# Two-layer attention, gating and feed-forward trunk with Winograd block products

A Trainium2 kernel in Tile, and a series of changes to it. Each change is traced through the code, then its result is given.

The kernel runs `DEPTH` = 2 layers over 256 tokens, streaming weights through `gen` tiles, splitting the projection and feed-forward weights into a high and a low F32R part, and summing three matmuls per product of these in PSUM. The projections use `plain_block`; the feed-forward uses `unit`, which, besides plain products, forms seven Winograd products of 2 × 2 blocks, with token halves as the rows of A and two weight matrices or column blocks as the columns of B. In `unit`, `early` and `p1` to `p7` build the weight sums, all but `U["e"]` in place, and `r1` to `r7` multiply them by the forms that `make_forms` derives from `xg`, collecting results in the banks "1", "X", "Y" and "Z". Attention, norms, transposes and form building are generator jobs that `run_jobs` interleaves with the matmuls, guided by a cost model and by leases on PSUM and temporary tiles. Tracked dependences between tile accesses supply the semaphores, and the 22 slots of `gen` are shared by raw weights, split weights and operands.

## The inputs

The reference program's inputs, by name, type and shape:

~~~text
x: float32 [1, 256, 2048]
mix_norm: float32 [2, 2048]
w_in: float32 [2, 2048, 7168]
a_ln_g: float32 [2, 8, 128]
a_ln_b: float32 [2, 8, 128]
a_w_s: float32 [2, 8, 128, 128]
a_b_s: float32 [2, 8, 128]
q_norm: float32 [2, 128]
k_norm: float32 [2, 128]
a_out_norm: float32 [2, 1024]
b_out_norm: float32 [2, 1024]
w_out: float32 [2, 2048, 2048]
ffn_norm: float32 [2, 2048]
w_gate: float32 [2, 2048, 5632]
w_up: float32 [2, 2048, 5632]
w_down: float32 [2, 5632, 2048]
~~~

## The kernel

This version passes the check below.

~~~python
from contextlib import ExitStack
import concourse.bass as bass
import concourse.tile as tile
from concourse import mybir
from concourse._compat import with_exitstack
from concourse.masks import make_identity
F32 = mybir.dt.float32
F32R = mybir.dt.float32r
BF16 = mybir.dt.bfloat16
ACTF = mybir.ActivationFunctionType
ALU = mybir.AluOpType
P = 128
D = 2048
SEQ = 256
NT = SEQ // P
DEPTH = 2
KD = D // P
NG = 8
NH = 8
HH = 4
W = 512
D_FF = 5632
NFF = D_FF // W
KFF = D_FF // P
A_WIDTH = 1024
DIL = ((128, 1), (512, 4), (2048, 16))
NQ = len(DIL)
EPS = 1e-6
BIG = 1e30
KC = 4
HK = 2
S_GU = 4
FORMS = ("11", "22", "S1", "S3", "S2", "12", "S4")
SLOTS = 22
PLAIN_RAW, PLAIN_RING = 3, 4
UNIT_RAW, UNIT_RING = 5, 6
CHUNKS = ((4, 4), (4, 4), (3, 2))
MM_NS = 227
FFN_LIMIT = 30000
H_NS = 4000
MARGIN_NS = 800
BACKLOG_NS = 4000
UNIT_NS = 3000
UNITS = 3
WARM = 9
X_NS = 3000
START_NS = 6000
class Queues:
    def __init__(self):
        self.pe = 0.0
        self.at = {"act": 0.0, "dve": 0.0, "pool": 0.0}
        self.chain = 0.0
    def spend(self, engine, ns):
        start = max(self.at[engine], self.chain, self.pe)
        self.at[engine] = start + ns
        self.chain = start + ns + 90
    def spend_pe(self, ns):
        self.pe = max(self.pe, self.chain) + ns
        self.chain = self.pe + 90
    def backlog(self):
        return max(self.at["act"], self.at["dve"]) - self.pe
class Engine:
    def __init__(self, queues, engine, name, cost):
        self._q, self._e, self._name, self._cost = queues, engine, name, cost
    def __getattr__(self, op):
        f = getattr(self._e, op)
        def call(**kw):
            n = 1
            for d in kw["out"].shape[1:]:
                n *= d
            self._q.spend(self._name, self._cost(op, n, kw))
            return f(**kw)
        return call
def act_cost(op, n, kw):
    return 150 + 0.84 * n + (0 if isinstance(kw.get("scale", 1.0), float) else 90)
def dve_cost(op, n, kw):
    if op == "bn_stats":
        n = 128
    return 120 + n * (0.52 if op == "tensor_scalar" else 1.05)
def pool_cost(op, n, kw):
    return 1000
class Lease:
    def __init__(self, q, n):
        self.q, self.free = q, [0.0] * n
    def can(self, n):
        return sum(f <= self.q.pe for f in self.free) >= n
    def take(self, n=1):
        if not self.can(n):
            yield lambda: self.can(n)
        self.free.sort()
        del self.free[:n]
    def give(self, n=1):
        self.free += [self.q.chain] * n
class Raw:
    def __init__(self, srcs, cap):
        self.srcs, self.cap, self.tile = srcs, cap, None
class Item:
    def __init__(self, slots, cap, prep, run):
        self.slots, self.cap, self.prep, self.run = slots, cap, prep, run
@with_exitstack
def trunk_kernel(ctx: ExitStack, tc: tile.TileContext, aps: dict):
    nc = tc.nc
    PSUM = bass.MemoryType.PSUM
    q = Queues()
    act = Engine(q, nc.scalar, "act", act_cost)
    dve = Engine(q, nc.vector, "dve", dve_cost)
    pool = Engine(q, nc.gpsimd, "pool", pool_cost)
    t2_lease = Lease(q, 2)
    rot_lease = Lease(q, 1)
    sd_lease = Lease(q, 2)
    sc_lease = Lease(q, 1)
    unit_lease = Lease(q, UNITS)
    mm_lease = Lease(q, 4)
    const = ctx.enter_context(tc.tile_pool(name="const", bufs=1))
    gen = ctx.enter_context(tc.tile_pool(name="gen", bufs=SLOTS))
    tmp = ctx.enter_context(tc.tile_pool(name="tmp", bufs=2))
    st_p = ctx.enter_context(tc.tile_pool(name="st_p", bufs=32))
    mm_p = ctx.enter_context(tc.tile_pool(name="mm_p", bufs=4, space=PSUM))
    sc_p = ctx.enter_context(tc.tile_pool(name="sc_p", bufs=1, space=PSUM))
    sd_p = ctx.enter_context(tc.tile_pool(name="sd_p", bufs=2, space=PSUM))
    def slot(shape, dtype, name):
        return gen.tile(list(shape), dtype, tag="g", name=name)
    def t2(name, shape=(P, W), dtype=F32):
        return tmp.tile(list(shape), dtype, tag="t2", name=name)
    def stat(name, shape):
        return st_p.tile(list(shape), F32, tag="st", name=name)
    def side(name, shape=(P, 2, SEQ)):
        return sd_p.tile(list(shape), F32, tag="sd", name=name)
    ident = const.tile([P, P], F32, name="ident")
    mhalf = const.tile([P, 16], F32, name="mhalf")
    junk = const.tile([P, W], BF16, name="junk")
    masks = const.tile([P, NQ, P + SEQ], BF16, name="masks")
    mixg = const.tile([P, DEPTH, KD], F32, name="mixg")
    ffng = const.tile([P, DEPTH, KD], F32, name="ffng")
    aog = const.tile([P, DEPTH, NG], F32, name="aog")
    bog = const.tile([P, DEPTH, NH], F32, name="bog")
    bs = const.tile([P, DEPTH, NG], F32, name="bs")
    xs = [const.tile([P, D], F32, name=f"xs{t}") for t in range(NT)]
    def rsqrt(out, in_, scale, n):
        flat = 1
        for d in n:
            flat *= d
        s = stat("rsq", [P, *n])
        e = mhalf[:, :flat]
        if len(n) == 2:
            e = e.rearrange("p (a b) -> p a b", a=n[0])
        dve.tensor_scalar(out=s, in0=in_, scalar1=scale, scalar2=EPS, op0=ALU.mult, op1=ALU.add)
        pool.tensor_tensor(out=out, in0=s, in1=e, op=ALU.pow)
    def pause(ns):
        q.chain = max(q.chain, q.pe) + ns
        yield
    class Job:
        def __init__(self, steps, limit):
            self.steps = steps
            self.limit = limit
            self.t = q.pe
            self.when = None
        def step(self):
            saved, q.chain = q.chain, self.t
            try:
                self.when = next(self.steps)
            except StopIteration:
                jobs.remove(self)
            self.t, q.chain = q.chain, saved
    jobs = []
    def add(steps, limit=BACKLOG_NS):
        jobs.append(Job(steps, limit))
        jobs.sort(key=lambda job: -job.limit)
    def run_jobs(extra=0):
        for job in list(jobs):
            if job.t + MARGIN_NS <= q.pe and (job.when is None or job.when()):
                if q.backlog() <= job.limit + extra:
                    job.step()
    def drain(ready):
        stuck = 0
        while not ready():
            assert stuck < 2000, "operand is never made"
            stuck += 1
            q.pe += 100
            run_jobs(1000)
    def split_scaled(hi, lo, src, g):
        act.activation(out=hi, in_=src, func=ACTF.Copy, scale=g)
        dve.scalar_tensor_tensor(
            out=lo, in0=src, scalar=g, in1=hi.bitcast(F32), op0=ALU.mult, op1=ALU.subtract)
    def transpose_pair(src_of, c0, name):
        tp = side(name)
        for i in range(2):
            for t in range(NT):
                q.spend_pe(108)
                nc.tensor.transpose(
                    out=tp[:, i, t * P:(t + 1) * P], in_=src_of(t)[:, (c0 + i) * P:(c0 + i + 1) * P],
                    identity=ident)
        return tp
    def quad_T(src_of, put, g_of, name, free=lambda: None):
        yield from sd_lease.take(2)
        both = slot([P, 2, 4, SEQ], F32R, name)
        hi, lo = both[:, 0], both[:, 1]
        tps = [transpose_pair(src_of, 2 * pr, name + "p") for pr in range(2)]
        free()
        yield
        for pr in range(2):
            tp = tps[pr]
            if g_of is None:
                sl = slice(2 * pr, 2 * pr + 2)
                act.activation(out=hi[:, sl, :], in_=tp, func=ACTF.Copy)
                dve.tensor_tensor(
                    out=lo[:, sl, :], in0=tp, in1=hi[:, sl, :].bitcast(F32), op=ALU.subtract)
            else:
                for i in range(2):
                    k = 2 * pr + i
                    split_scaled(hi[:, k, :], lo[:, k, :], tp[:, i, :], g_of(k))
            sd_lease.give()
            if pr == 0:
                yield
        put(hi, lo)
    class Layer:
        pass
    layers = [Layer() for _ in range(DEPTH)]
    for l, L in enumerate(layers):
        L.l = l
        L.xT = {}
        L.fT = {}
        L.aT = {}
        L.bT = {}
        L.hT = {}
        L.kv = {}
        L.kvt = {}
        L.tab_ready = False
    def operand(table):
        def get(kt, t):
            drain(lambda: kt // 4 in table)
            hi, lo = table[kt // 4]
            sl = slice(t * P, (t + 1) * P)
            return hi[:, kt % 4, sl], lo[:, kt % 4, sl]
        return get
    def row_scale(ssq, n, width, name):
        r = const.tile([P, NT], F32, name=name)
        s = stat("rs", [P, NT])
        dve.tensor_reduce(out=s, in_=ssq, axis=mybir.AxisListType.X, op=ALU.add)
        rsqrt(r, s, 1.0 / width, (NT,))
        return r
    def layer_consts(L):
        l = L.l
        yield from pause(9000)
        yield from t2_lease.take(2)
        tabs = slot([P, 2, 4 * SEQ], F32, "tab")
        L.tab = tabs[:, 0, :].rearrange("p (a b t d) -> p a b t d", a=2, b=2, t=NT)
        cs = tabs[:, 1, :2 * NT * P].rearrange("p (j t d) -> p j t d", j=2, t=NT)
        nc.sync.dma_start(out=cs, in_=aps["cs"])
        g = [t2("gn", (P, 2, P)) for _ in range(2)]
        for i, nm in enumerate(("k_norm", "q_norm")):
            nc.sync.dma_start(out=g[i], in_=aps[nm][l].partition_broadcast(P))
        yield from pause(6000)
        for i in range(2):
            for j in range(2):
                for t in range(NT):
                    dve.scalar_tensor_tensor(
                        out=L.tab[:, j, i, t, :], in0=cs[:, j, t, :],
                        scalar=1.0 if i == 0 else -(P ** -0.5), in1=g[i][:, j, :],
                        op0=ALU.mult, op1=ALU.mult)
            t2_lease.give()
            yield
        L.tab_ready = True
        yield from pause(50000)
        ln = slot([P, 2, A_WIDTH], F32, "ln")
        L.lng, L.lnb = ln[:, 0, :], ln[:, 1, :]
        L.wsT = tabs[:, 1, :].rearrange("p (g d) -> p g d", g=NG)
        nc.sync.dma_start(out=L.lng, in_=aps["a_ln_g"][l].partition_broadcast(P))
        nc.sync.dma_start(out=L.lnb, in_=aps["a_ln_b"][l].partition_broadcast(P))
        nc.sync.dma_start(out=L.wsT, in_=aps["a_w_s"][l])
        yield from pause(9000)
        pool.affine_select(
            out=L.wsT, in_=L.wsT, pattern=[[0, NG], [1, P]], compare_op=ALU.is_ge, fill=0.0,
            base=0, channel_multiplier=-1)
    def qk_done(L, pair, first):
        def job(Z):
            yield lambda: hasattr(L, "r")
            ssq = stat("qss", [P, NT, HH])
            for t in range(NT):
                for h in range(HH):
                    act.activation(
                        out=junk[:, :P], in_=Z[t][:, h * P:(h + 1) * P], func=ACTF.Square,
                        scale=L.r[:, t:t + 1], accum_out=ssq[:, t, h:h + 1])
                yield
            f = stat("qf", [P, NT, HH])
            rsqrt(f, ssq, 1.0 / P, (NT, HH))
            yield lambda: L.tab_ready
            yield from rot_lease.take()
            rot = slot([P, 4, W], F32, "rot")
            f2 = stat("qf2", [P, NT, HH])
            for t in range(NT):
                dve.tensor_scalar(
                    out=f2[:, t, :], in0=f[:, t, :], scalar1=L.r[:, t:t + 1], scalar2=None,
                    op0=ALU.mult)
            ro = []
            pns = []
            for t in range(NT):
                pn = rot[:, t, :].rearrange("p (h d) -> p h d", h=HH)
                dve.tensor_tensor(
                    out=pn, in0=Z[t].rearrange("p (h d) -> p h d", h=HH),
                    in1=f2[:, t, :].unsqueeze(2).to_broadcast([P, HH, P]), op=ALU.mult)
                pns.append(pn)
                yield
            mm_lease.give(2)
            for t in range(NT):
                pn = pns[t]
                o = rot[:, NT + t, :].rearrange("p (h d) -> p h d", h=HH)
                A, B = (L.tab[:, j, 0 if first else 1:2, t, :] for j in range(2))
                hf = P // 2
                def each(tab):
                    n = tab.shape[2]
                    return tab.unsqueeze(2).to_broadcast([P, tab.shape[1], HH // tab.shape[1], n])
                def heads(a):
                    return a.rearrange("p (c h) d -> p c h d", c=A.shape[1])
                for a, b in ((0, hf), (hf, 0)):
                    dve.tensor_tensor(
                        out=heads(o[:, :, a:a + hf]), in0=heads(pn[:, :, b:b + hf]),
                        in1=each(B[:, :, a:a + hf]), op=ALU.mult)
                yield
                dve.tensor_tensor(
                    out=heads(pn), in0=heads(pn), in1=each(A), op=ALU.mult)
                dve.tensor_tensor(out=o, in0=o, in1=pn, op=ALU.add)
                ro.append(o.rearrange("p h d -> p (h d)"))
                yield
            yield from sd_lease.take(2)
            if pair not in L.kvt:
                L.kvt[pair] = slot([P, 2, HH, SEQ], F32, "qkT")
            dst = L.kvt[pair][:, 0 if first else 1]
            tps = [transpose_pair(lambda t: ro[t], 2 * pr, "qkp") for pr in range(2)]
            rot_lease.give()
            yield
            for pr in range(2):
                act.activation(out=dst[:, 2 * pr:2 * pr + 2, :], in_=tps[pr], func=ACTF.Copy)
                sd_lease.give()
            if first:
                L.kv[pair, "k"], L.kv[pair, 0] = dst[:, 0:2], dst[:, 2:4]
            else:
                L.kv[pair, 1], L.kv[pair, 2] = dst[:, 0:2], dst[:, 2:4]
        return job
    def v_done(L, half):
        def job(Z):
            vb = slot([P, 2, NT, W], F32, "vb")
            v, b_out = vb[:, 0], vb[:, 1]
            for t in range(NT):
                act.activation(out=v[:, t, :], in_=Z[t], func=ACTF.Copy, scale=L.r[:, t:t + 1])
            mm_lease.give(2)
            left = [HH * NT]
            for pair in (2 * half, 2 * half + 1):
                yield lambda: all((pair, w) in L.kv for w in ("k", 0, 1, 2))
                for h in range(2):
                    for t in range(NT):
                        yield from unit_lease.take()
                        yield from sc_lease.take()
                        add(attn_unit(L, pair, h, t, v, b_out, left), UNIT_NS)
                        yield
            yield lambda: not left[0]
            for t in range(NT):
                act.activation(
                    out=junk, in_=b_out[:, t, :], func=ACTF.Square,
                    accum_out=L.bss[:, t, half:half + 1])
            yield
            if half == 1:
                L.r_b = row_scale(L.bss, 2, 1024, f"rb{L.l}")
            yield from quad_T(
                lambda t: b_out[:, t, :], lambda hi, lo: L.bT.__setitem__(half, (hi, lo)),
                lambda k: bog[:, L.l, half * HH + k:half * HH + k + 1], "bT")
        return job
    def attn_unit(L, pair, h, t, v, b_out, left):
        n = (t + 1) * P
        kT = L.kv[pair, "k"]
        c0 = (pair % 2 * 2 + h) * P
        sp = slot([P, 2, NQ + 1, n], F32, "sp")
        s, p = sp[:, 0], sp[:, 1]
        ps = s[:, NQ, :]
        pT = p[:, NQ, :].rearrange("p (c k) -> p c k", k=P)
        sc = sc_p.tile([P, 2 * W], F32, tag="sc", name="sc")
        sc = sc[:, :NQ * SEQ].rearrange("p (g k) -> p g k", g=NQ)
        for g in range(NQ):
            q.spend_pe(1.67 * n)
            nc.tensor.matmul(
                out=sc[:, g, :n], lhsT=L.kv[pair, g][:, h, t * P:(t + 1) * P], rhs=kT[:, h, :n],
                start=True, stop=True)
        yield
        m = stat("m", [P, 1])
        moff = 0 if t == 0 else P
        dve.tensor_tensor_reduce(
            out=s[:, :NQ, :], in0=sc[:, :, :n], in1=masks[:, :, moff:moff + n], scale=1.0,
            scalar=3.0e38, op0=ALU.add, op1=ALU.min, accum_out=m)
        sc_lease.give()
        lsum = stat("l", [P, 1])
        act.activation(
            out=p[:, :NQ, :], in_=s[:, :NQ, :], func=ACTF.Exp, scale=-1.0, bias=m, accum_out=lsum)
        yield
        dve.tensor_tensor(out=ps, in0=p[:, 0, :], in1=p[:, 1, :], op=ALU.add)
        dve.tensor_tensor(out=ps, in0=ps, in1=p[:, 2, :], op=ALU.add)
        rl = stat("rl", [P, 1])
        dve.reciprocal(out=rl, in_=lsum)
        yield
        yield from sd_lease.take()
        tp = side("pT", (P, t + 1, P))
        for c in range(t + 1):
            q.spend_pe(108)
            nc.tensor.transpose(out=tp[:, c, :], in_=ps[:, c * P:(c + 1) * P], identity=ident)
        yield
        act.activation(out=pT, in_=tp, func=ACTF.Copy)
        sd_lease.give()
        yield
        yield from sd_lease.take()
        o = side("o", (P, P))
        for c in range(t + 1):
            q.spend_pe(214)
            nc.tensor.matmul(
                out=o, lhsT=pT[:, c, :], rhs=v[:, c, c0:c0 + P], start=c == 0, stop=c == t)
        yield
        act.activation(
            out=b_out[:, t, c0:c0 + P], in_=o, func=ACTF.Copy, scale=rl)
        sd_lease.give()
        unit_lease.give()
        left[0] -= 1
    def gv_done(L, blk):
        def job(Z):
            yield from t2_lease.take(2)
            if blk == 0:
                L.vh = slot([P, 2, NT, HH, P], F32, "vh")
            vh = L.vh[:, blk]
            vg = []
            for t in range(NT):
                a = t2("vg")
                act.activation(out=a, in_=Z[t], func=ACTF.Gelu, scale=L.r[:, t:t + 1])
                vg.append(a)
            mm_lease.give(2)
            yield
            mv = stat("mv", [P, NT, HH, 2])
            for t in range(NT):
                for g in range(HH):
                    bst = stat("bst", [P, 6])
                    dve.bn_stats(out=bst, in_=vg[t][:, g * P:(g + 1) * P])
                    dve.bn_aggr(out=mv[:, t, g, :], in_=bst)
                yield
            rstd = stat("rstd", [P, NT, HH])
            rsqrt(rstd, mv[:, :, :, 1], 1.0, (NT, HH))
            yield
            for t in range(NT):
                for g in range(HH):
                    dve.tensor_scalar(
                        out=vh[:, t, g, :], in0=vg[t][:, g * P:(g + 1) * P],
                        scalar1=mv[:, t, g, 0:1], scalar2=rstd[:, t, g:g + 1],
                        op0=ALU.subtract, op1=ALU.mult)
                t2_lease.give()
                yield
                flat = vh[:, t, :, :].rearrange("p h d -> p (h d)")
                sl = slice(blk * W, (blk + 1) * W)
                dve.tensor_tensor(out=flat, in0=flat, in1=L.lng[:, sl], op=ALU.mult)
                dve.tensor_tensor(out=flat, in0=flat, in1=L.lnb[:, sl], op=ALU.add)
                yield
            L.kv["vh", blk] = vh
        return job
    def gu_done(L, blk):
        def job(Z):
            uo = slot([P, 2, NT, HH, P], F32, "uo")
            ug, ao = uo[:, 0], uo[:, 1]
            for t in range(NT):
                act.activation(
                    out=ug[:, t, :, :].rearrange("p h d -> p (h d)"), in_=Z[t], func=ACTF.Gelu,
                    scale=L.r[:, t:t + 1])
            mm_lease.give(2)
            yield lambda: ("vh", blk) in L.kv
            vh = L.kv["vh", blk]
            yield from sd_lease.take(2)
            gts = [side("gt", (P, 2, NT, P)) for pr in range(2)]
            for g in range(HH):
                q.spend_pe(427)
                nc.tensor.matmul(
                    out=gts[g // 2][:, g % 2, :, :], lhsT=L.wsT[:, blk * HH + g, :],
                    rhs=vh[:, :, g, :], start=True, stop=True)
            yield
            for g in range(HH):
                dve.scalar_tensor_tensor(
                    out=ao[:, :, g, :], in0=gts[g // 2][:, g % 2, :, :],
                    scalar=bs[:, L.l, blk * HH + g:blk * HH + g + 1], in1=ug[:, :, g, :],
                    op0=ALU.add, op1=ALU.mult)
                if g % 2:
                    sd_lease.give()
            yield
            rows = [ao[:, t, :, :].rearrange("p h d -> p (h d)") for t in range(NT)]
            for t in range(NT):
                act.activation(
                    out=junk, in_=rows[t], func=ACTF.Square, accum_out=L.ass[:, t, blk:blk + 1])
            yield from quad_T(
                lambda t: rows[t], lambda hi, lo: L.aT.__setitem__(blk, (hi, lo)),
                lambda k: aog[:, L.l, blk * HH + k:blk * HH + k + 1], "aT")
            if blk == 1:
                L.r_a = row_scale(L.ass, 2, 1024, f"ra{L.l}")
        return job
    class Forms:
        def __init__(self, halves, s):
            self.halves, self.s, self.ready = halves, s, set()
        def at(self, f):
            h = self.halves[FORMS.index(f)]
            return h[:, 0, :self.s, :], h[:, 1, :self.s, :]
        def get(self, f, k):
            drain(lambda: f in self.ready)
            hi, lo = self.at(f)
            return hi[:, k, :], lo[:, k, :]
    def form_halves(n, name):
        tiles = [slot([P, 2, 2, 4, P], F32R, name) for _ in range(n // 2)]
        return [t[:, h] for t in tiles for h in range(2)]
    def raw_T(src_of, dst, g_of, name, free=lambda: None):
        yield from sd_lease.take(2)
        tps = [transpose_pair(src_of, 2 * pr, name) for pr in range(2)]
        free()
        yield
        for pr in range(2):
            if g_of is None:
                act.activation(out=dst[:, 2 * pr:2 * pr + 2, :], in_=tps[pr], func=ACTF.Copy)
            else:
                for i in range(2):
                    k = 2 * pr + i
                    act.activation(
                        out=dst[:, k, :], in_=tps[pr][:, i, :], func=ACTF.Copy, scale=g_of(k))
            sd_lease.give()
            yield
    def make_forms(F, xg):
        def quarter(t, h):
            return xg[:, h, :F.s, t * P:(t + 1) * P]
        a11, a12, a21, a22 = quarter(0, 0), quarter(0, 1), quarter(1, 0), quarter(1, 1)
        def split(f, src):
            hi, lo = F.at(f)
            act.activation(out=hi, in_=src, func=ACTF.Copy)
            dve.tensor_tensor(out=lo, in0=src, in1=hi.bitcast(F32), op=ALU.subtract)
            F.ready.add(f)
        split("11", a11)
        split("22", a22)
        dve.tensor_tensor(out=a22, in0=a21, in1=a22, op=ALU.add)
        dve.tensor_tensor(out=a21, in0=a11, in1=a21, op=ALU.subtract)
        yield
        split("S1", a22)
        split("12", a12)
        dve.tensor_tensor(out=a11, in0=a22, in1=a11, op=ALU.subtract)
        dve.tensor_tensor(out=a12, in0=a12, in1=a11, op=ALU.subtract)
        yield
        split("S2", a11)
        split("S3", a21)
        split("S4", a12)
    def x_columns(j, ssq, put, g_of, scale_done):
        cols = slice(j * W, (j + 1) * W)
        for t in range(NT):
            act.activation(
                out=junk, in_=xs[t][:, cols], func=ACTF.Square, accum_out=ssq[:, t, j:j + 1])
        yield from put(j, lambda t: xs[t][:, cols], lambda k: g_of(4 * j + k))
        if j == D // W - 1:
            scale_done()
    def put_plain(table, name):
        def put(j, src_of, g_of):
            yield from quad_T(src_of, lambda hi, lo: table.__setitem__(j, (hi, lo)), g_of, name)
        return put
    def put_f(L):
        plain = put_plain(L.fT, "fT")
        def put(j, src_of, g_of):
            if j >= 2:
                yield from plain(j, src_of, g_of)
                return
            if j == 0:
                L.xg = slot([P, 2, 4, SEQ], F32, "xg")
            yield from raw_T(src_of, L.xg[:, j], g_of, "fTp")
            if j == 1:
                L.f_halves = form_halves(8, "fF")
                L.fF = Forms(L.f_halves, S_GU)
                yield from make_forms(L.fF, L.xg)
        return put
    def wout_done(L, j, part):
        def job(Z):
            yield lambda: hasattr(L, "r_" + part)
            cols = slice(j * W, (j + 1) * W)
            r = L.r_a if part == "a" else L.r_b
            for t in range(NT):
                dve.scalar_tensor_tensor(
                    out=xs[t][:, cols], in0=Z[t], scalar=r[:, t:t + 1], in1=xs[t][:, cols],
                    op0=ALU.mult, op1=ALU.add)
            mm_lease.give(2)
            yield
            if part == "a":
                def scale_done():
                    L.r2 = row_scale(L.fss, 4, D, f"r2{L.l}")
                yield from x_columns(j, L.fss, put_f(L), lambda k: ffng[:, L.l, k:k + 1], scale_done)
        return job
    class Chunk:
        def __init__(self, L, j0, n, s):
            self.L, self.j0, self.n, self.s = L, j0, n, s
            self.table, self.F, self.xg = {}, None, None
        def put_h(self, j, src_of, free):
            i = j - self.j0
            if i >= 2:
                yield from quad_T(
                    src_of, lambda hi, lo: self.table.__setitem__(i, (hi, lo)), None, "hT", free)
                return
            if i == 0:
                self.xg = slot([P, 2, 4, SEQ], F32, "xg")
            yield from raw_T(src_of, self.xg[:, i], None, "hTp", free)
            if i == 1:
                s = self.s
                if s < 4:
                    both = slot([P, 2, 2, 4 - s, SEQ], F32R, "hR")
                    rest = self.xg[:, :, s:, :]
                    for h in range(2):
                        act.activation(out=both[:, 0, h], in_=rest[:, h], func=ACTF.Copy)
                        dve.tensor_tensor(
                            out=both[:, 1, h], in0=rest[:, h], in1=both[:, 0, h].bitcast(F32),
                            op=ALU.subtract)
                    yield
                    flat = both.rearrange("p a h k t -> p a (h k) t")
                    self.table["r"] = (flat[:, 0], flat[:, 1])
                F = Forms(form_halves(6, "hF") + [self.L.f_halves[7]], s)
                self.F = F
                yield from make_forms(F, self.xg)
        def form(self, f, k):
            drain(lambda: self.F is not None)
            return self.F.get(f, k)
    def from_table(table, key, k):
        def get(t):
            drain(lambda: key in table)
            hi, lo = table[key]
            return hi[:, k, t * P:(t + 1) * P], lo[:, k, t * P:(t + 1) * P]
        return get
    def gu_bank(L, j, chunk):
        s = {}
        def done(n, t, bank):
            if n == 0:
                yield lambda: hasattr(L, "r2")
                yield from t2_lease.take(1)
                s[t] = t2("s")
                act.activation(out=s[t], in_=bank, func=ACTF.Silu, scale=L.r2[:, t:t + 1])
                mm_lease.give()
                return
            yield lambda: t in s
            dve.scalar_tensor_tensor(
                out=s[t], in0=bank, scalar=L.r2[:, t:t + 1], in1=s[t], op0=ALU.mult, op1=ALU.mult)
            mm_lease.give()
            s["n"] = s.get("n", 0) + 1
            if s["n"] < NT:
                return
            yield from pause(H_NS)
            yield from chunk.put_h(j, lambda t: s[t], lambda: t2_lease.give(2))
        return done
    def down_bank(L, pair, chunk, last):
        N = layers[L.l + 1] if L.l + 1 < DEPTH else None
        left = {0: NT, 1: NT}
        def done(n, t, bank):
            j = 2 * pair + n
            cols = slice(j * W, (j + 1) * W)
            dve.tensor_tensor(out=xs[t][:, cols], in0=bank, in1=xs[t][:, cols], op=ALU.add)
            mm_lease.give()
            if last and N is None:
                nc.sync.dma_start(out=aps["out"][t * P:(t + 1) * P, cols], in_=xs[t][:, cols])
            left[n] -= 1
            if not last or N is None or left[n]:
                return
            yield
            def scale_done():
                N.r = row_scale(N.xss, 4, D, f"r1{N.l}")
            yield from x_columns(
                j, N.xss, put_plain(N.xT, "xT"), lambda k: mixg[:, N.l, k:k + 1], scale_done)
        return done
    raws, items = [], []
    early_at = {}
    live = [0]
    n_raw = [0]
    n_prep = [0]
    held = [0]
    def dma_one(r):
        n = sum(src.shape[1] for src in r.srcs)
        r.tile = slot([P, n, W], F32, "raw")
        k = 0
        for src in r.srcs:
            nc.sync.dma_start(out=r.tile[:, k:k + src.shape[1], :], in_=src)
            k += src.shape[1]
        live[0] += 1
    def dma_more():
        while n_raw[0] < len(raws) and live[0] < raws[n_raw[0]].cap:
            dma_one(raws[n_raw[0]])
            n_raw[0] += 1
    def need(r):
        while r.tile is None:
            dma_one(raws[n_raw[0]])
            n_raw[0] += 1
        return r.tile
    def split_w(src, parts=1):
        n = src.shape[1]
        if 2 * n <= 4:
            both = slot([P, 2, n, W], F32R, "w")
            wh, wl = both[:, 0], both[:, 1]
        else:
            wh, wl = slot([P, n, W], F32R, "wh"), slot([P, n, W], F32R, "wl")
        saved, q.chain = q.chain, q.pe
        for k in range(parts):
            sl = slice(k * n // parts, (k + 1) * n // parts)
            act.activation(out=wh[:, sl, :], in_=src[:, sl, :], func=ACTF.Copy)
            dve.tensor_tensor(
                out=wl[:, sl, :], in0=src[:, sl, :], in1=wh[:, sl, :].bitcast(F32), op=ALU.subtract)
        q.chain = saved
        return wh, wl
    def w_sum(out, in0, in1, op):
        saved, q.chain = q.chain, q.pe
        dve.tensor_tensor(out=out, in0=in0, in1=in1, op=op)
        q.chain = saved
    def mm3(out, x, wh, wl, start, stop):
        hi, lo = x
        for n, (a, b) in enumerate(((hi, wh), (hi, wl), (lo, wh))):
            nc.tensor.matmul(
                out=out, lhsT=a, rhs=b, start=start and n == 0, stop=stop and n == 2,
                skip_group_check=True)
    def plain_block(src, kts, operand_of, done, first=None, limit=BACKLOG_NS):
        st = {}
        for i in range(0, len(kts), KC):
            r = Raw([src[kts[i] // KC]], PLAIN_RAW)
            raws.append(r)
            for h in range(0, KC, HK):
                def prep(it, parts=1, r=r, h=h):
                    it.w = split_w(need(r)[:, h:h + HK, :], parts)
                    if h + HK == KC:
                        live[0] -= 1
                def run(it, i=i, h=h):
                    if i + h == 0:
                        if first is not None:
                            add(layer_consts(first), 20000)
                        drain(lambda: len(mm_lease.free) >= 2)
                        del mm_lease.free[:2]
                        st["Z"] = [mm_p.tile([P, W], F32, tag="mm", name=f"Z{t}") for t in range(NT)]
                    wh, wl = it.w
                    for k in range(HK):
                        n = i + h + k
                        for t in range(NT):
                            mm3(st["Z"][t], operand_of(kts[n], t), wh[:, k, :], wl[:, k, :],
                                n == 0, n == len(kts) - 1)
                        q.pe += 3 * NT * MM_NS
                        run_jobs()
                    if i + h + HK == len(kts):
                        add(done(st["Z"]), limit)
                items.append(Item(1, PLAIN_RING, prep, run))
    def unit(s, quarter, plains, form, done, lead=1):
        bank = {}
        b11, b12, b22, b21 = (Raw([quarter(*kn)], UNIT_RAW) for kn in ((0, 0), (0, 1), (1, 1), (1, 0)))
        raws.extend((b11, b12, b22, b21))
        U = {}
        def new_bank(name):
            drain(lambda: mm_lease.free)
            mm_lease.free.pop(0)
            bank[name] = mm_p.tile([P, W], F32, tag="mm", name="C" + name)
        def copy(out, in_):
            saved, q.chain = q.chain, q.pe
            act.activation(out=out, in_=in_, func=ACTF.Copy)
            q.chain = saved
        def early():
            x11, x12, x22 = need(b11), need(b12), need(b22)
            U["e"] = slot([P, s, W], F32, "e")
            live[0] += 1
            w_sum(U["e"], x12, x11, ALU.subtract)
            w_sum(x12, x22, x12, ALU.subtract)
        def p1(it, parts=1):
            it.w = split_w(b11.tile)
            w_sum(b11.tile, b12.tile, b11.tile, ALU.add)
        def p5(it, parts=1):
            it.w = split_w(U["e"])
            live[0] -= 1
        def p6(it, parts=1):
            it.w = split_w(b11.tile)
        def p2(it, parts=1):
            w_sum(b11.tile, need(b21), b11.tile, ALU.subtract)
            it.w = split_w(b21.tile)
            live[0] -= 1
        def p7(it, parts=1):
            it.w = split_w(b12.tile)
            live[0] -= 1
        def p3(it, parts=1):
            it.w = split_w(b22.tile)
            live[0] -= 1
        def p4(it, parts=1):
            it.w = split_w(b11.tile)
            live[0] -= 1
        def product(it, f, name, start):
            wh, wl = it.w
            for k in range(s):
                x = form(f, k)
                mm3(bank[name], x, wh[:, k, :], wl[:, k, :], start and k == 0, k == s - 1)
                q.pe += 3 * MM_NS
                run_jobs()
        def r1(it):
            new_bank("1")
            product(it, "11", "1", True)
            new_bank("X")
            copy(bank["X"], bank["1"])
        def r5(it):
            new_bank("Z")
            product(it, "S1", "Z", True)
            U["s5"], U["s3"] = (tmp.tile([P, W], F32, tag="u", name=n) for n in ("s5", "s3"))
            copy(U["s5"], bank["Z"])
        def r6(it):
            product(it, "S2", "X", False)
            new_bank("Y")
            copy(bank["Y"], bank["X"])
        def r2(it):
            product(it, "12", "1", False)
        def r7(it):
            product(it, "S3", "X", False)
            copy(U["s3"], bank["X"])
        def r3(it):
            product(it, "S4", "Y", False)
            w_sum(bank["Z"], bank["Z"], U["s3"], ALU.add)
        def r4(it):
            product(it, "22", "X", False)
            w_sum(bank["Y"], bank["Y"], U["s5"], ALU.add)
        for p, r in ((p1, r1), (p5, r5), (p6, r6), (p2, r2), (p7, r7), (p3, r3), (p4, r4)):
            items.append(Item(1 if s <= 2 else 2, UNIT_RING, p, r))
        early_at[len(items) - 7 - lead] = early
        names = {(0, 0): "1", (1, 0): "Y", (0, 1): "X", (1, 1): "Z"}
        for i, (n, srcs, ops) in enumerate(plains):
            r = Raw(srcs, UNIT_RAW)
            raws.append(r)
            def prep(it, parts=1, r=r):
                it.w = split_w(need(r))
                live[0] -= 1
            def run(it, i=i, n=n, ops=ops):
                wh, wl = it.w
                for t in range(NT):
                    for k, op in enumerate(ops):
                        mm3(bank[names[n, t]], op(t), wh[:, k, :], wl[:, k, :], False, k == len(ops) - 1)
                        q.pe += 3 * MM_NS
                        run_jobs()
                    if i >= len(plains) - 2:
                        add(done(n, t, bank[names[n, t]]), FFN_LIMIT)
            items.append(Item(2, UNIT_RING, prep, run))
    for l, L in enumerate(layers):
        L.xss = const.tile([P, NT, 4], F32, name=f"xss{l}")
        L.fss = const.tile([P, NT, 4], F32, name=f"fss{l}")
        L.ass = const.tile([P, NT, 2], F32, name=f"ass{l}")
        L.bss = const.tile([P, NT, 2], F32, name=f"bss{l}")
        kd = list(range(KD))
        order = []
        for half in range(2):
            for pair in range(2):
                order += [qk_done(L, 2 * half + pair, True), qk_done(L, 2 * half + pair, False)]
                if pair == 0:
                    order.append(v_done(L, half))
        for blk in range(2):
            order += [gv_done(L, blk), gu_done(L, blk)]
        for j, done in enumerate(order):
            plain_block(aps["w_in"][l, j], kd, operand(L.xT), done, L if j == 0 else None)
        for j, part in ((0, "b"), (1, "b"), (0, "a"), (1, "a"), (2, "b"), (2, "a"), (3, "b"), (3, "a")):
            kts = list(range(8)) if part == "a" else list(range(8, 16))
            tab = operand(L.aT if part == "a" else L.bT)
            plain_block(
                aps["w_out"][l, j], kts, (lambda kt, t, tab=tab: tab(kt % 8, t)), wout_done(L, j, part),
                limit=FFN_LIMIT)
        j0 = 0
        for ci, (n, s) in enumerate(CHUNKS):
            chunk = Chunk(L, j0, n, s)
            for j in range(j0, j0 + n):
                gate, up = aps["w_gate"][l, j], aps["w_up"][l, j]
                plains = []
                for kt4 in (2, 3):
                    ops = [from_table(L.fT, kt4, k) for k in range(4)]
                    plains += [(0, [gate[kt4]], ops), (1, [up[kt4]], ops)]
                unit(S_GU, lambda k, n, w=(gate, up): w[n][k], plains,
                     lambda f, k, L=L: (drain(lambda: hasattr(L, "fF")), L.fF.get(f, k))[1],
                     gu_bank(L, j, chunk), 1 if j else 5)
            for pair in range(2):
                w = aps["w_down"][l, 2 * pair], aps["w_down"][l, 2 * pair + 1]
                plains = []
                if s < 4:
                    ops = [from_table(chunk.table, "r", k) for k in range(2 * (4 - s))]
                    plains += [(n_, [w[n_][j0 + i][:, s:, :] for i in range(2)], ops) for n_ in range(2)]
                for i in range(2, n):
                    ops = [from_table(chunk.table, i, k) for k in range(4)]
                    plains += [(n_, [w[n_][j0 + i]], ops) for n_ in range(2)]
                unit(s, lambda k, n, w=w, j0=j0, s=s: w[n][j0 + k][:, :s, :], plains, chunk.form,
                     down_bank(L, pair, chunk, ci == len(CHUNKS) - 1))
            j0 += n
    def prep_next(parts=1):
        it = items[n_prep[0]]
        it.prep(it, parts)
        n_prep[0] += 1
        held[0] += it.slots
        if n_prep[0] - 1 in early_at:
            early_at[n_prep[0] - 1]()
    def prep_more():
        while n_prep[0] < len(items) and held[0] + items[n_prep[0]].slots <= items[n_prep[0]].cap:
            prep_next()
            dma_more()
    def first_xT(L):
        nc.sync.dma_start(out=mixg, in_=aps["mix_norm"])
        stages = [slot([P, 2, 4, SEQ], F32, "xstage") for _ in range(2)]
        stage = [st[:, h] for st in stages for h in range(2)]
        parts = [(r, k, 1 if n == 0 and k < HK else HK)
                 for n in range(PLAIN_RAW) for r in (raws[n],)
                 for k in ((0, 1, 2) if n == 0 else (0, 2))]
        take = [2] + [1] * 7
        for h in range(KD // 2):
            sl = slice(h % 2 * 2, h % 2 * 2 + 2)
            nc.sync.dma_start(out=stage[h // 2][:, sl, :], in_=aps["xT"][h // 2][:, sl, :])
            for r, k, n in parts[:take[h]]:
                if r.tile is None:
                    r.tile = slot([P, KC, W], F32, "raw")
                    live[0] += 1
                    n_raw[0] += 1
                nc.sync.dma_start(out=r.tile[:, k:k + n, :], in_=r.srcs[0][:, k:k + n, :])
            del parts[:take[h]]
        for j in range(4):
            both = slot([P, 2, 4, SEQ], F32R, "xT")
            hi, lo = both[:, 0], both[:, 1]
            for k in range(4):
                g = mixg[:, 0, 4 * j + k:4 * j + k + 1]
                if j == 0:
                    dve.tensor_scalar(
                        out=hi[:, k, :], in0=stage[j][:, k, :], scalar1=g, scalar2=None, op0=ALU.mult)
                    dve.scalar_tensor_tensor(
                        out=lo[:, k, :], in0=stage[j][:, k, :], scalar=g, in1=hi[:, k, :].bitcast(F32),
                        op0=ALU.mult, op1=ALU.subtract)
                else:
                    split_scaled(hi[:, k, :], lo[:, k, :], stage[j][:, k, :], g)
                if k == 0 and j == 0:
                    prep_next(2)
                elif k % 2 and j < 2 and n_prep[0] < PLAIN_RING:
                    prep_next()
            L.xT[j] = (hi, lo)
            if j:
                yield
    def first_r(L):
        yield from pause(X_NS)
        for t in range(NT):
            nc.sync.dma_start(out=xs[t], in_=aps["x"][t * P:(t + 1) * P, :])
            yield from pause(3000)
        for t in range(NT):
            for j in range(4):
                act.activation(
                    out=junk, in_=xs[t][:, j * W:(j + 1) * W], func=ACTF.Square,
                    accum_out=L.xss[:, t, j:j + 1])
            yield
        L.r = row_scale(L.xss, 4, D, "r10")
        yield from pause(12000)
        for dst, nm in ((ffng, "ffn_norm"), (aog, "a_out_norm"), (bog, "b_out_norm"),
                        (bs, "a_b_s"), (masks, "masks")):
            nc.sync.dma_start(out=dst, in_=aps[nm])
    with tc.manual_schedule():
        nc.vector.memset(junk, 0.0)
        act.activation(out=mhalf, in_=junk[:, :16], func=ACTF.Copy)
        nc.vector.memset(mhalf, -0.5)
        warm = side("warm", (P, W))
        for _ in range(WARM):
            nc.tensor.matmul(out=warm, lhsT=junk[:, :P], rhs=junk, start=True, stop=True)
        make_identity(nc, ident)
        load = first_xT(layers[0])
        next(load)
        q.pe = max(q.at["act"], q.at["dve"]) - START_NS
        q.chain = q.pe
        add(load, 20000)
        add(first_r(layers[0]), 20000)
        for n, it in enumerate(items):
            if n:
                held[0] -= items[n - 1].slots
            prep_more()
            dma_more()
            it.run(it)
        drain(lambda: not jobs)
def _lay_w(a):
    import numpy as np
    l, k, n = a.shape
    a = a.reshape(l, k // (P * KC), KC, P, n // W, W)
    return np.ascontiguousarray(a.transpose(0, 4, 1, 3, 2, 5))
def _in_order():
    u, gv, q, k, v = 0, NG, 2 * NG, 2 * NG + NQ * NH, 2 * NG + (NQ + 1) * NH
    order = []
    for half in range(2):
        for pair in range(2):
            h = half * HH + pair * 2
            for base in (k, q, q + NH, q + 2 * NH):
                order += [base + h, base + h + 1]
            if pair == 0:
                order += [v + half * HH + i for i in range(HH)]
    for blk in range(2):
        for base in (gv, u):
            order += [base + blk * HH + i for i in range(HH)]
    return order
def _constants():
    import ml_dtypes
    import numpy as np
    f = np.float32
    pos = np.arange(SEQ, dtype=f)
    inv = f(1.0) / (f(10000.0) ** (np.arange(0, P, 2, dtype=f) / f(P)))
    ang = (pos[:, None] * inv[None, :]).astype(f)
    cos, sin = np.cos(ang).astype(f), np.sin(ang).astype(f)
    cs = np.stack([np.concatenate([cos, cos], 1), np.concatenate([-sin, sin], 1)])
    cs = np.ascontiguousarray(cs.reshape(2, NT, P, P).transpose(2, 0, 1, 3))
    d = np.arange(SEQ)[:, None] - np.arange(SEQ)[None, :]
    m = np.stack([(d >= 0) & (d % r == 0) & (d <= w) for w, r in DIL], 1)
    m = np.where(m, f(0), f(BIG))
    m = np.concatenate([m[:P, :, :P], m[P:, :, :]], 2)
    return cs, m.astype(ml_dtypes.bfloat16)
def kernel(**inputs):
    import numpy as np
    import concourse.bacc as bacc
    from concourse.bass_utils import run_bass_kernel_spmd
    a = {k: np.asarray(v) for k, v in inputs.items()}
    x = a["x"].reshape(SEQ, D)
    def per_row(g):
        return np.ascontiguousarray(g.reshape(DEPTH, -1, P).transpose(2, 0, 1))
    def with_swap(g):
        h = P // 2
        return np.ascontiguousarray(
            np.stack([g, np.concatenate([g[:, h:], g[:, :h]], 1)], 1)).reshape(DEPTH, 2 * P)
    cs, masks = _constants()
    arrays = {
        "x": np.ascontiguousarray(x),
        "xT": np.ascontiguousarray(x.T.reshape(4, 4, P, SEQ).transpose(0, 2, 1, 3)),
        "mix_norm": per_row(a["mix_norm"]),
        "ffn_norm": per_row(a["ffn_norm"]),
        "a_out_norm": per_row(a["a_out_norm"]),
        "b_out_norm": per_row(a["b_out_norm"]),
        "a_b_s": per_row(a["a_b_s"]),
        "a_ln_g": a["a_ln_g"].reshape(DEPTH, A_WIDTH),
        "a_ln_b": a["a_ln_b"].reshape(DEPTH, A_WIDTH),
        "a_w_s": np.ascontiguousarray(a["a_w_s"].transpose(0, 3, 1, 2)),
        "q_norm": with_swap(a["q_norm"]),
        "k_norm": with_swap(a["k_norm"]),
        "w_in": _lay_w(
            a["w_in"].reshape(DEPTH, D, -1, P)[:, :, _in_order(), :].reshape(DEPTH, D, -1)),
        "w_out": _lay_w(a["w_out"]),
        "w_gate": _lay_w(a["w_gate"]),
        "w_up": _lay_w(a["w_up"]),
        "w_down": _lay_w(a["w_down"]),
        "cs": cs,
        "masks": masks,
    }
    nc = bacc.Bacc("TRN2", target_bir_lowering=False, num_devices=1)
    aps, feed = {}, {}
    for name, arr in arrays.items():
        feed[f"in_{name}"] = arr
        aps[name] = nc.dram_tensor(
            f"in_{name}", arr.shape, mybir.dt.from_np(arr.dtype), kind="ExternalInput").ap()
    aps["out"] = nc.dram_tensor("out_0", (SEQ, D), F32, kind="ExternalOutput").ap()
    with tile.TileContext(nc) as tc:
        trunk_kernel(tc, aps)
    res = run_bass_kernel_spmd(nc, [feed], core_ids=[0])
    return res.results[0]["out_0"].reshape(1, SEQ, D)
~~~

## The check

Each version is built for the chip and then run in the instruction-level simulator with its race detector on. The run must end, and the outputs must be finite and agree with the reference within bounds. A version can fail by a data race (a PSUM bank conflict among them), a semaphore race, a deadlock, NaN or inf, wrong values, a read of memory that it has not written, or a refusal by the build. The simulator fills memory that was never written with NaN and refuses most reads of bytes that still belong to an earlier tile. Tile gives a tile its slot at its first write; tiles of one tag take their slots in the order in which the code first writes them, while other ready work may be reordered; a deadlock over slots is found when the kernel is built.

## Change 1, to the kernel above

~~~diff
--- before.py
+++ after.py
@@ -30,7 +30,7 @@
 KC = 4
 HK = 2
 S_GU = 4
-FORMS = ("11", "22", "S1", "S3", "S2", "12", "S4")
+FORMS = ("11", "22", "S1", "S3", "-S2", "12", "S4")
 SLOTS = 22
 PLAIN_RAW, PLAIN_RING = 3, 4
 UNIT_RAW, UNIT_RING = 5, 6
@@ -536,10 +536,10 @@
         yield
         split("S1", a22)
         split("12", a12)
-        dve.tensor_tensor(out=a11, in0=a22, in1=a11, op=ALU.subtract)
-        dve.tensor_tensor(out=a12, in0=a12, in1=a11, op=ALU.subtract)
+        dve.tensor_tensor(out=a11, in0=a11, in1=a22, op=ALU.subtract)
+        dve.tensor_tensor(out=a12, in0=a12, in1=a11, op=ALU.add)
         yield
-        split("S2", a11)
+        split("-S2", a11)
         split("S3", a21)
         split("S4", a12)
     def x_columns(j, ssq, put, g_of, scale_done):
@@ -764,9 +764,10 @@
             live[0] -= 1
         def p6(it, parts=1):
             it.w = split_w(b11.tile)
+            nc.gpsimd.dma_start(
+                out=b11.tile, in_=quarter(1, 0), accum_op=ALU.add, max_dma_last_dim=2 * W)
         def p2(it, parts=1):
-            w_sum(b11.tile, need(b21), b11.tile, ALU.subtract)
-            it.w = split_w(b21.tile)
+            it.w = split_w(need(b21))
             live[0] -= 1
         def p7(it, parts=1):
             it.w = split_w(b12.tile)
@@ -795,7 +796,7 @@
             U["s5"], U["s3"] = (tmp.tile([P, W], F32, tag="u", name=n) for n in ("s5", "s3"))
             copy(U["s5"], bank["Z"])
         def r6(it):
-            product(it, "S2", "X", False)
+            product(it, "-S2", "X", False)
             new_bank("Y")
             copy(bank["Y"], bank["X"])
         def r2(it):
~~~

The change stores `"-S2"` in place of `"S2"`, and replaces `p2`'s subtraction into `b11.tile` with an accumulating DMA of `quarter(1, 0)` issued in `p6`. Two things are to be checked: whether the DMA lands after `p6`'s split reads `b11.tile` and before `p4`'s does, and whether `p1` leaves `b11.tile` with the sign that `"-S2"` and the DMA's addition need.

`p6` calls `split_w(b11.tile)` and then issues the DMA into that tile. `p4` splits it four preps later; `p2`, `p7` and `p3` read only `b21.tile`, `b12.tile` and `b22.tile`. The tracked dependences hold the DMA until both reads of the split are done, and hold `p4`'s reads until the DMA completes. The order holds.

`early` leaves T1 = B12 − B11 in `U["e"]` and B22 − B12 in `b12.tile`. `p1` runs `w_sum(b11.tile, b12.tile, b11.tile, ALU.add)`, so the tile holds T2 = B22 − B12 + B11, positive. The form is now A11 − S1 = −S2. `r6` therefore adds −S2·T2 to bank "X", which holds A11·B11 and needs +S2·T2.

`copy(bank["Y"], bank["X"])` carries the error to "Y", and `s3` carries it to "Z", so three of the four banks are off by 2·S2·T2. A second fault follows in `r4`: the DMA leaves B21 + T2 where form "22" needs B21 − T2. `r6` is emitted first and spoils more banks. Every unit yields wrong sums.

Verdict: it gives wrong values.

Result: the version gave wrong values.

~~~text
output 0 (1, 256, 2048): relative error 1.650e+01 (under 2e-2 is asked for); farthest at (0, 202, 1016): -1590.9825439453125 for 26.731361389160156
~~~

## Change 2, to the kernel above

~~~diff
--- before.py
+++ after.py
@@ -639,7 +639,6 @@
             s["n"] = s.get("n", 0) + 1
             if s["n"] < NT:
                 return
-            yield from pause(H_NS)
             yield from chunk.put_h(j, lambda t: s[t], lambda: t2_lease.give(2))
         return done
     def down_bank(L, pair, chunk, last):
~~~

The change removes `pause(H_NS)` from `gu_bank`, so `chunk.put_h` may start in the same job step as the last multiply into `s[t]`. Two things are to be checked: whether both `s[t]` tiles are written, in code order, before `put_h` transposes them and returns `t2_lease`, and whether the earlier first writes of `put_h`'s `gen` tiles still find slots among `SLOTS` without a circular wait.

Each `gu_bank` gets four jobs: n = 0 and n = 1 for each of `NT` = 2 values of t. With n = 0 a job takes one `t2_lease` entry and writes Silu into `s[t]`; with n = 1 it waits for `t in s`, multiplies into `s[t]` and raises `s["n"]`. `if s["n"] < NT` lets only the second multiplier reach `put_h`, so all four writes precede its eight transposes in code, and `free` returns the two entries after those. `pause` only moved `q.chain` and yielded. Blocks stay in order too: the next `raw_T` needs both `sd_lease` entries, and the second comes back after the last copy into `xg`.

The ring holds at most 6 slots, raws with `U["e"]` 5, `fF` and `fT` 6. A chunk of four adds `xg` plus three form tiles, later three forms plus two `hT`: at most 5, and 6 + 5 + 6 + 5 = 22 = `SLOTS`. In the last chunk `xg`, `hR` and three forms also make 5. Starting sooner brings the last reads of `xg` forward as well, so each first write finds a slot whose readers stand earlier in code.

Verdict: it passes the check.

Result: the version passed the check.

## Change 3, to the kernel above

~~~diff
--- before.py
+++ after.py
@@ -30,7 +30,7 @@
 KC = 4
 HK = 2
 S_GU = 4
-FORMS = ("11", "22", "S1", "S3", "S2", "12", "S4")
+FORMS = ("11", "22", "S1", "S3", "-S2", "12", "S4")
 SLOTS = 22
 PLAIN_RAW, PLAIN_RING = 3, 4
 UNIT_RAW, UNIT_RING = 5, 6
@@ -536,10 +536,10 @@
         yield
         split("S1", a22)
         split("12", a12)
-        dve.tensor_tensor(out=a11, in0=a22, in1=a11, op=ALU.subtract)
-        dve.tensor_tensor(out=a12, in0=a12, in1=a11, op=ALU.subtract)
+        dve.tensor_tensor(out=a11, in0=a11, in1=a22, op=ALU.subtract)
+        dve.tensor_tensor(out=a12, in0=a12, in1=a11, op=ALU.add)
         yield
-        split("S2", a11)
+        split("-S2", a11)
         split("S3", a21)
         split("S4", a12)
     def x_columns(j, ssq, put, g_of, scale_done):
@@ -758,15 +758,16 @@
             w_sum(x12, x22, x12, ALU.subtract)
         def p1(it, parts=1):
             it.w = split_w(b11.tile)
-            w_sum(b11.tile, b12.tile, b11.tile, ALU.add)
+            w_sum(b11.tile, U["e"], b22.tile, ALU.subtract)
         def p5(it, parts=1):
             it.w = split_w(U["e"])
             live[0] -= 1
         def p6(it, parts=1):
             it.w = split_w(b11.tile)
+            nc.gpsimd.dma_start(
+                out=b11.tile, in_=quarter(1, 0), accum_op=ALU.add, max_dma_last_dim=2 * W)
         def p2(it, parts=1):
-            w_sum(b11.tile, need(b21), b11.tile, ALU.subtract)
-            it.w = split_w(b21.tile)
+            it.w = split_w(need(b21))
             live[0] -= 1
         def p7(it, parts=1):
             it.w = split_w(b12.tile)
@@ -795,7 +796,7 @@
             U["s5"], U["s3"] = (tmp.tile([P, W], F32, tag="u", name=n) for n in ("s5", "s3"))
             copy(U["s5"], bank["Z"])
         def r6(it):
-            product(it, "S2", "X", False)
+            product(it, "-S2", "X", False)
             new_bank("Y")
             copy(bank["Y"], bank["X"])
         def r2(it):
~~~

The change stores `"-S2"`, makes `p1` write `U["e"]` minus `b22.tile` into `b11.tile`, and has an accumulating DMA in `p6` replace `p2`'s subtraction. Two things are to be checked: whether `p1`'s difference has the sign that `"-S2"` and the addition of `quarter(1, 0)` need, and whether the DMA is ordered between the reads of `b11.tile` by `p6`'s and `p4`'s splits.

`early` leaves T1 = B12 − B11 in `U["e"]`; `p5` only reads it, after `p1`, and `b22.tile` stays B22. `p1` thus writes T1 − B22 = −T2 into `b11.tile`, after its split has read B11. `make_forms` stores A11 − S1 = −S2, and `a12` becomes A12 + (−S2) = S4. `r6` adds (−S2)(−T2) = S2·T2. The DMA makes the tile B21 − T2, which `r4` multiplies by A22. Bank "X" is then A11·B11 + S2·T2 + S3·T3 + A22·(B21 − T2). Since S2 − A22 = −S3 and T3 − T2 = −B11, this is A21·B11 + A22·B21. The signs hold.

In `p6` the split by ACT and DVE precedes the DMA in code, and `p4`'s split follows it; nothing between them touches `b11.tile`. The Trainium skill (DMA: Bandwidth & Descriptors) gives accumulation to GpSimd's queue and asks that other accesses be kept apart by the completion semaphore, which the tracked dependences on the tile supply. Source and destination are both [P, s, W]. No `gen` tile is added.

Verdict: it passes the check.

Result: the version passed the check.

## Change 4, to the kernel above

~~~diff
--- before.py
+++ after.py
@@ -530,17 +530,22 @@
             dve.tensor_tensor(out=lo, in0=src, in1=hi.bitcast(F32), op=ALU.subtract)
             F.ready.add(f)
         split("11", a11)
+        yield
         split("22", a22)
+        yield
         dve.tensor_tensor(out=a22, in0=a21, in1=a22, op=ALU.add)
         dve.tensor_tensor(out=a21, in0=a11, in1=a21, op=ALU.subtract)
         yield
         split("S1", a22)
+        yield
+        dve.tensor_tensor(out=a11, in0=a22, in1=a11, op=ALU.subtract)
+        split("S3", a21)
+        yield
         split("12", a12)
-        dve.tensor_tensor(out=a11, in0=a22, in1=a11, op=ALU.subtract)
+        yield
+        split("S2", a11)
+        yield
         dve.tensor_tensor(out=a12, in0=a12, in1=a11, op=ALU.subtract)
-        yield
-        split("S2", a11)
-        split("S3", a21)
         split("S4", a12)
     def x_columns(j, ssq, put, g_of, scale_done):
         cols = slice(j * W, (j + 1) * W)
~~~

The change reorders the splits and in-place sums of `make_forms` and puts a `yield` between most of them. Two things are to be checked: whether every split and sum reads its quarter of `xg` in the state its form requires, and whether the `gen` tiles first written between the added yields fit in `SLOTS` while `xg` stays live, with no circular wait.

The splits "11" and "22" read `a11` and `a22` before any sum. Then `a22` becomes A21 + A22 = S1 and `a21` becomes A11 − A21 = S3, both from unchanged inputs. After split "S1", `a11` becomes S1 − A11 = S2; its old value has no reader left. "S3" reads `a21`, "12" reads `a12` still unchanged, "S2" reads `a11`, and last `a12` becomes A12 − S2 for "S4". No other job writes `xg` at the yields, because blocks from the third on use `quad_T`. Each `F.ready.add(f)` follows its split, and `get` drains on it. All seven forms are right.

First writes of form tiles still run in the order of `FORMS` pairs: "11", "S1", "12". Ring 6, raws 5, `fF` and `fT` 6, `xg` 1 and three form tiles make 21; one `hT` makes 22 = `SLOTS`. The second `hT` comes two units later, 2 × 60 calls of `run_jobs` against eight pieces here. In the last chunk `hR` makes 22, and `hT` follows the final gate unit, when five of the six f tiles have no reader left. For `L.fF`, ring 6, raws 5, `aT` and `bT` 4, `xg`, four form tiles and one `fT` make 21; the second `fT` follows the last readers of `aT` and `bT`. No wait points forward.

Verdict: it passes the check.

Result: the version passed the check.

## Change 5, on top of change 3

~~~diff
--- before.py
+++ after.py
@@ -764,10 +764,9 @@
             live[0] -= 1
         def p6(it, parts=1):
             it.w = split_w(b11.tile)
-            nc.gpsimd.dma_start(
-                out=b11.tile, in_=quarter(1, 0), accum_op=ALU.add, max_dma_last_dim=2 * W)
         def p2(it, parts=1):
-            it.w = split_w(need(b21))
+            w_sum(b11.tile, need(b21), b11.tile, ALU.subtract)
+            it.w = split_w(b21.tile)
             live[0] -= 1
         def p7(it, parts=1):
             it.w = split_w(b12.tile)
~~~

The change drops the accumulating DMA from `p6` and restores in `p2` the subtraction of `b11.tile` from `need(b21)`, keeping `"-S2"` and the present `p1`. Two things are to be checked: whether `p2`'s result in `b11.tile` is the operand that form `"22"` needs in `r4`, and whether `p6`'s split has read `b11.tile` before `p2` overwrites it.

In the version it starts from, `p1` writes `U["e"]` − `b22.tile` = (B12 − B11) − B22 into `b11.tile`, which is −T2 for T2 = B22 − B12 + B11. `p2` now computes `need(b21)` minus that tile: B21 − (−T2) = B21 + T2. `p4` splits this for `r4`, which multiplies by form "22". Before `r4`, bank "X" holds A11·B11 + S2·T2 + S3·T3, correct because (−S2)(−T2) = S2·T2. The bank should end as A21·B11 + A22·B21, which requires A22·(B21 − T2). It ends 2·A22·T2 too large.

`p6` and `p2` are prepared in that order, and the write in `p2` waits for both reads of `p6`'s split by the tracked dependences. That order holds, and `r6` gets the intended −T2.

`names` maps "X" to n = 0, t = 1, so every unit gives wrong sums for tokens 128 to 255: in the gate of each feed-forward block and in down-projection column blocks 0 and 2. "1", "Y" and "Z" are untouched within a unit, since `s3` is copied before `r4`.

Verdict: it gives wrong values.

Result: the version gave wrong values.

~~~text
output 0 (1, 256, 2048): relative error 1.890e+00 (under 2e-2 is asked for); farthest at (0, 215, 1465): 246.63107299804688 for -9.494220733642578
~~~

## Change 6, to the kernel above

~~~diff
--- before.py
+++ after.py
@@ -764,9 +764,10 @@
             live[0] -= 1
         def p6(it, parts=1):
             it.w = split_w(b11.tile)
+            nc.gpsimd.dma_start(
+                out=b11.tile, in_=quarter(1, 0), accum_op=ALU.add, max_dma_last_dim=2 * W)
         def p2(it, parts=1):
-            w_sum(b11.tile, need(b21), b11.tile, ALU.subtract)
-            it.w = split_w(b21.tile)
+            it.w = split_w(need(b21))
             live[0] -= 1
         def p7(it, parts=1):
             it.w = split_w(b12.tile)
~~~

The change replaces `p2`'s subtraction into `b11.tile` with a DMA in `p6` that adds `quarter(1, 0)` to that tile, leaving the forms and `p1` as they are. Two things are to be checked: whether the DMA is ordered after `p6`'s split and before `p4`'s, and whether the sum it leaves in `b11.tile` equals the operand that `r4` multiplies by `"22"`.

In `p6`, `split_w(b11.tile)` reads the tile on ACT and DVE, and the DMA into it follows in code. `p2` now splits only `need(b21)`; `p7` and `p3` use `b12.tile` and `b22.tile`; `p4` is the next reader of `b11.tile`. Tracked dependences put the DMA after the first split and before the last. The Trainium skill (DMA: Bandwidth & Descriptors) lists accumulation as a GpSimd DMA feature, and the issue is on `nc.gpsimd`. The order holds.

`early` turns `b12.tile` into B22 − B12, and `p1` adds it to B11, so `b11.tile` holds T2 = B22 − B12 + B11. Form "S2" times T2 in `r6` is right. The DMA then adds B21, leaving B21 + T2. Before `r4`, bank "X" is A11·B11 + S2·T2 + S3·T3. Because S2 − A22 = −S3 and T3 − T2 = −B11, only A22·(B21 − T2) completes it to A21·B11 + A22·B21. With B21 + T2 it is off by 2·A22·T2. "X" is n = 0, t = 1, so tokens 128 to 255 get wrong gate and down sums in every unit.

Verdict: it gives wrong values.

Result: the version gave wrong values.

~~~text
output 0 (1, 256, 2048): relative error 1.890e+00 (under 2e-2 is asked for); farthest at (0, 215, 1465): 246.63101196289062 for -9.494094848632812
~~~
